# A change to a kernel

A Trainium2 kernel in raw Bass. Each change is traced through the code before it is run; then its result is given, and at the end why.

## The inputs

From the reference program:

~~~python
D_MODEL = 1024
BATCH = 1
SEQ = 256
DEPTH = 1
CHUNK = 64
N_PREV_CHUNKS = 8
HEAD_DIM = 64
N_HEADS_A = 8
REL_CLIP = 128
N_HEADS_B = 8
N_KV_B = 2
N_IDX_HEADS = 8
IDX_DIM = 64
TOPK_MAX = 256
Q_BLOCK = 128
ROPE_THETA = 500000.0
ROT_DIM = HEAD_DIM // 4
D_FF = 2816
EPS = 1e-6
WIDTH_A = N_HEADS_A * HEAD_DIM
WIDTH_B = N_HEADS_B * HEAD_DIM
WIDTH_KV_B = N_KV_B * HEAD_DIM
SPLIT_SIZES = (WIDTH_A, WIDTH_A, WIDTH_A,
               WIDTH_B, WIDTH_KV_B, WIDTH_KV_B,
               N_IDX_HEADS * IDX_DIM, IDX_DIM,
               N_IDX_HEADS,
               D_MODEL, D_MODEL)
D_IN = sum(SPLIT_SIZES)
DEPTH_2 = 4
N_MIXERS = 3
SB_HEADS = 16
SB_HEAD_DIM = D_MODEL // SB_HEADS
SB_Q_BLOCK = 128
CONV_WIDTH = 3
GLA_HEADS = 4
GLA_DK = D_MODEL // 2
GLA_DV = D_MODEL
GLA_DK_HEAD = GLA_DK // GLA_HEADS
GLA_DV_HEAD = GLA_DV // GLA_HEADS
GLA_GATE_RANK = 16
GLA_GATE_NORMALIZER = 16.0
GLA_CHUNK = 64
D_FF_2 = 4 * D_MODEL
RMS_EPS = 1e-6
_drawn_inputs = setup_inputs
def setup_inputs(seed=0):
    out = dict(first_inputs(seed))
    for name, value in second_inputs(seed + 1).items():
        if name != "x":
            out[name + "_2"] = value
    return out
def setup_inputs(seed=0):
    import zlib
    import numpy as np
    out = dict(_drawn_inputs(seed))
    spreads = {}
    factors = {'n3_g': 3.928, 'gla_b_gate_2': 3.127, 'gla_head_norm_2': 6.81}
    for name, (base, spread) in spreads.items():
        noise = np.random.default_rng([zlib.crc32(name.encode()), seed]).standard_normal(out[name].shape)
        drawn = base * np.exp(spread * noise) if base else spread * noise
        out[name] = __import__('jax').numpy.asarray(drawn.astype(out[name].dtype))
    for name, factor in factors.items():
        out[name] = (out[name] * factor).astype(out[name].dtype)
    return out
~~~

## The kernel

This version passes the check below. Parts that the changes do not touch are left out, as marked.

~~~python
from contextlib import ExitStack
import numpy as np
import concourse.bass as bass
from concourse import mybir
F32 = mybir.dt.float32
F32R = mybir.dt.float32r
ALU = mybir.AluOpType
ACT = mybir.ActivationFunctionType
AX_X = mybir.AxisListType.X
P = 128
SEQ = 256
NT = SEQ // P
D = 1024
KT = D // P
BANK = 512
PANELS = 4
PART = PANELS * BANK
EPS = 1e-6
FAR = -1.0e30
TAKEN = -3.0e38
FF1 = 2816
FF1_STEP = 256
# ... lines 23 to 27 left out
C_QB, C_QI, C_KB, C_KI, C_VB, C_WI = 0, 512, 1024, 1152, 1280, 1408
C_QA, C_KA, C_VA, C_GA, C_GB = 1536, 2048, 2560, 3072, 4096
PCOLS = 5120
ROPE_HEADS = 20
TOPK = 64
SPAN = 384
K_ID, K_ONES, K_GT, K_LT, K_LE, K_COS, K_SIN, KCOLS = 0, 128, 256, 384, 512, 576, 608, 640
ARENA = 6656
EXP_LN_SET = 6
QK_BANKS = {"mix_ab": 9, "mix_sb": 8, "mix_conv": 4, "mix_gla": 4}
def kind_is(stages, i, *kinds):
    return stages[i]["kind"] in kinds
def stage_list():
    st = []
    cnt = {}
    def add(kind, **kw):
        kw["kind"] = kind
        st.append(kw)
        return kw
    add("bound", add=None, final=False, turn=True)
    add("gated"); add("bound", add=0.5, final=False, turn=True)
    add("lin", doubles=5); add("mix_ab"); add("branch"); add("turn"); add("out")
    add("bound", add=1.0, final=False, turn=True)
    add("gated"); add("bound", add=0.5, final=True, turn=True)
    for layer in range(DEPTH2):
        add("lin", doubles=3)
        add(("mix_sb", "mix_conv", "mix_gla")[layer % 3])
        if layer % 3 == 2:
            add("turn")
        add("out"); add("bound", add="rms", final=False, turn=True)
        add("squared"); add("bound", add="rms", final=False, turn=layer < DEPTH2 - 1)
    add("store")
    run = {k: 0 for k in ("gain", "y", "xt", "x", "acc", "lin", "tr", "up", "sq", "gt", "chain",
                          "sb", "qk", "qka", "qkd", "rms", "ffn")}
    for s in st:
        s.update({"n_" + k: v for k, v in run.items()})
        kind = s["kind"]
        if kind in QK_BANKS:
# ... lines 66 to 68 left out
        if kind == "bound":
# ... lines 70 to 73 left out
            if s["add"] is not None:
                run["x"] += 1
            if s["final"]:
                run["gain"] += 1
                run["chain"] += NT
                run["x"] += 1
            if s["turn"]:
                run["gain"] += 1
                run["chain"] += 1
        if kind == "turn" or kind == "bound" and s["turn"]:
            run["tr"] += 1
            run["xt"] += 1
        if kind in ("branch", "mix_gla") or kind == "bound" and s["turn"]:
            run["y"] += 1
        if kind in ("mix_ab", "mix_sb", "mix_conv"):
            run["xt"] += 1
        if kind in ("out", "gated", "squared"):
            run["acc"] += 1
            run["ffn"] += kind != "out"
        if kind == "lin":
            run["lin"] += 2 * s["doubles"]
        elif kind == "mix_sb":
            run["sb"] += 1
        elif kind == "mix_gla":
            run["gain"] += 1
            run["chain"] += NT
        elif kind == "gated":
            run["up"] += FF1_ITERS
            run["gt"] += FF1_ITERS
        elif kind == "squared":
            run["up"] += FF2_ITERS
            run["sq"] += FF2_ITERS
    for before, s in zip(st, st[1:]):
        if before["kind"] == "turn" or before["kind"] == "bound" and before["turn"]:
            s["turns_here"] = before
    for i, s in enumerate(st):
        s["woven"] = st[i + 1] if kind_is(st, i, "lin") and kind_is(st, i + 1, "mix_conv", "mix_gla") else None
        s["norms"] = sum(b["kind"] == "bound" and b["turn"] for b in st[:i])
        s["xt"], s["xt_tr"] = s["n_xt"], s["n_tr"]
        s["y"] = s["n_y"] - (s["kind"] == "turn")
    return st, run
def constants():
    c = np.zeros((P, KCOLS), np.float32)
    p = np.arange(P)[:, None]
    f = np.arange(P)[None, :]
    c[:, K_ID:K_ID + P] = p == f
    c[:, K_ONES:K_ONES + P] = 1.0
    c[:, K_GT:K_GT + P] = p > f
    c[:, K_LT:K_LT + P] = p < f
    c[:, K_LE:K_LE + 64] = (p % 64) <= f[:, :64]
    inv = np.power(np.float32(500000.0), -np.arange(0, 16, 2, dtype=np.float32) / np.float32(16)).astype(np.float32)
    ang = (np.arange(SEQ, dtype=np.float32)[:, None] * inv[None, :]).astype(np.float32)
    cos = np.cos(ang).astype(np.float32).reshape(NT, P, 8)
    sin = np.sin(ang).astype(np.float32).reshape(NT, P, 8)
    for t in range(NT):
        c[:, K_COS + 16 * t:K_COS + 16 * t + 16] = np.concatenate([cos[t], cos[t]], 1)
        c[:, K_SIN + 16 * t:K_SIN + 16 * t + 16] = np.concatenate([-sin[t], sin[t]], 1)
    return c
def build(nc, x_in, w_parts, gains, const_in, bias_line, conv_w, gla_low, gla_up, gla_b, out):
    STAGES, TOTAL = stage_list()
    with ExitStack() as ctx:
        def sb(name, shape, dt=F32):
            return ctx.enter_context(nc.sbuf_tensor(name, shape, dt))
        def sem(name):
            return ctx.enter_context(nc.semaphore(name))
        raw = [sb(f"raw{s}", [P, PART]) for s in range(4)]
        whi = [sb(f"whi{s}", [P, PART], F32R) for s in range(4)]
        wlo = [sb(f"wlo{s}", [P, PART], F32R) for s in range(4)]
# ... lines 142 to 159 left out
        ps = ctx.enter_context(nc.psum_tensor("ps", [P, 8, BANK], F32))
        ident = const[:, K_ID:K_ID + P]
        Y = arena[:, 0:2048].rearrange("p (t d) -> p t d", t=NT)
        R = arena[:, 2048:3072].rearrange("p (t f) -> p t f", t=NT)
        H = arena[:, 3072:4096].rearrange("p (t f) -> p t f", t=NT)
        JUNK = [arena[:, 2048:3072], arena[:, 3072:4096]]
        SUM_NORM, FINAL_NORM, ROW_NORM = 0, 2, 4
        RS, NEG_RS = 7, 8
        EG = arena[:, 4096:4608].rearrange("p (t f) -> p t f", t=NT)
        BIAS = arena[:, 4608:6656].rearrange("p (h k) -> p h k", h=8)
        ROPE_A = arena[:, 3584:3904].rearrange("p (h e) -> p h e", e=16)
        ROPE_B = arena[:, 3904:4224].rearrange("p (h e) -> p h e", e=16)
        REL = [proj[:, 0, 0:384], proj[:, 0, 384:768]]
        IXS = proj[:, 0, 768:1152]
        MSK = proj[:, 1, 0:384]
        SC = [proj[:, 0, 1536:1920], proj[:, 0, 1920:2304], proj[:, 1, 384:768], proj[:, 1, 768:1152]]
        PTB = [proj[:, 1, 1536:1920], proj[:, 1, 1920:2304]] + REL
        spare = [arena[:, 4096 + SPAN * i:4096 + SPAN * (i + 1)] for i in range(6)]
        spare += [proj[:, t, 3072 + SPAN * i:3072 + SPAN * (i + 1)] for t in range(NT) for i in range(5)]
        SA, SN, SL, SW = spare[0:4], spare[4:8], spare[8:12], spare[12:16]
        B_BANKS = (1, 3, 4, 5)
        HT = arena[:, 2048:4112].rearrange("p (k n) -> p k n", k=KT)
        AC = arena[:, 4112:6160].rearrange("p (k n) -> p k n", k=KT)
        GQK = arena[:, 0:2048]
        GC = arena[:, 2048:3072]
        GL = arena[:, 3072:4096]
        GQX = arena[:, 4096:5120]
        GQI = arena[:, 5120:6144]
        LOW = arena[:, 6144:6400]
        SQUARES = arena[:, 6144:6400]
        WLOW_HI = hhi[:, 0, 0, :].rearrange("p (k n) -> p k n", n=16)
        WLOW_LO = hlo[:, 0, 0, :].rearrange("p (k n) -> p k n", n=16)
        EL = arena[:, 6400:6416]
        GKN = GQK[:, 0:1024]
        STATES = [GL, GC, proj[:, 0, 3072:4096]]
        UPDATE_BANKS = (6, 4, 6)
        GK = [proj[:, 0, 3072:3328], proj[:, 0, 3328:3840], proj[:, 0, 3840:4608], proj[:, 1, 3072:4096]]
        GKS = proj[:, 1, 4096:5120]
        GS = proj[:, 0, 4608:5120]
        def acc_tile(t):
            return ps[:, 2 * t:2 * t + 2, :].rearrange("p b n -> p (b n)")
# ... lines 201 to 241 left out
        dve_step = sem("dve_step")
# ... lines 243 to 293 left out
        state_ready = sem("state_ready")
        go_ready = sem("go_ready")
        swish_ready = sem("swish_ready")
        swish_done = sem("swish_done")
        out_done = sem("out_done")
        GAINS = TOTAL["gain"]
        def first_turned(index):
            return 1 if STAGES[index - 1]["kind"] == "mix_gla" else 0
        def last_down(down_slots):
            return [3] if down_slots == [2] else down_slots
        def more_weights(index):
            return any(s["kind"] in ("gated", "squared", "lin", "out", "branch") for s in STAGES[index + 1:])
        class Slots:
            def __init__(self):
                self.n = [0, 0, 0, 0]
            def take(self, s):
                self.n[s] += 1
                return self.n[s] - 1
        class Steps:
            def __init__(self, eng, s):
                self.eng, self.s, self.n = eng, s, 0
            def __call__(self, ins):
                self.n += 1
                ins.then_inc(self.s, 1)
                self.eng.wait_ge(self.s, self.n)
        block = ctx.enter_context(nc.Block())
        @block.sync
        def _(sp):
# ... lines 322 to 324 left out
            def load_part(s, part, n):
                if not isinstance(n, int) or n >= 1:
                    sp.wait_ge(lo_ready[s], n)
                sp.dma_start(raw[s][:], w_parts[bass.ds(part, 1), :, :].rearrange("a p n -> (a p) n")
                             ).then_inc(raw_in[s], 16)
            def load_parts(slot_ids):
                for s in slot_ids:
                    load_part(s, state["part"], slots.take(s))
                    state["part"] += 1
            def loop_parts(slot_ids, first, last):
                base, part0 = list(slots.n), state["part"]
                with sp.Fori(first, last) as i:
                    for j, s in enumerate(slot_ids):
                        load_part(s, (i - first) * len(slot_ids) + (part0 + j), (i - first) + base[s])
                for s in slot_ids:
                    slots.n[s] += last - first
                state["part"] += (last - first) * len(slot_ids)
            def load_gains(upto):
                while gains_sent[0] < min(upto, GAINS):
                    q = gains_sent[0]
                    if q >= 2:
                        sp.wait_ge(gain_used, q - 1)
                    sp.dma_start(gain[:, q % 2, :], gains[q:q + 1, :].to_broadcast([P, D])
                                 ).then_inc(gain_in[q % 2], 16)
                    gains_sent[0] += 1
            def load_ffn(down_slots, s, iters):
                load_parts([0, 1])
                load_parts([0, 1] + down_slots)
                load_gains(s["n_gain"] + 2)
                loop_parts([0, 1] + down_slots, 2, iters)
                load_parts(last_down(down_slots))
# ... lines 356 to 375 left out
        def _(act):
# ... lines 377 to 385 left out
            def split_hi(s, n):
                act.wait_ge(raw_in[s], (n + 1) * 16)
                if not isinstance(n, int) or n >= 1:
                    act.wait_ge(w_used[s], n)
                nc.scalar.activation(whi[s][:], raw[s][:], ACT.Copy).then_inc(hi_ready[s], 1)
            def split_next(ids):
                for s in ids:
                    split_hi(s, slots.take(s))
            def split_early(index):
                if more_weights(index):
                    split_next([0, 1])
            def sigmoid(g):
                step(nc.scalar.activation(g, g, ACT.Exp, scale=-1.0))
                step(nc.scalar.activation(g, g, ACT.Ln, bias=1.0))
                return nc.scalar.activation(g, g, ACT.Exp, scale=-1.0)
            def chain_log(st, c0, c1, chain):
                act.wait_ge(var_ready, chain + 1)
                nc.scalar.activation(st[:, 2, c0:c1], st[:, 1, c0:c1], ACT.Ln).then_inc(log_ready, 1)
                act.wait_ge(log_ready, chain + 1)
                nc.scalar.activation(st[:, 3, c0:c1], st[:, 2, c0:c1], ACT.Exp, scale=-0.5).then_inc(rs_ready, 1)
            def ffn(index, s, iters, gated):
                dslots = [2] if gated else [2, 3]
                up0 = s["n_up"]
                kt = 2 if gated else 4
                def hidden_hi(i):
                    act.wait_ge(ht_ready, i + (up0 + 1))
                    nc.scalar.activation(hhi[:, :, 0:kt, :], ps[:, 6:8, 0:kt * P].rearrange("p t (k n) -> p t k n", k=kt),
                                         ACT.Copy).then_inc(hhi_ready, 1)
                def activate(i, n1):
                    act.wait_ge(w_used[1], n1 + 1)
                    if gated:
                        if not isinstance(i, int) or i >= 1:
                            act.wait_ge(h_ready, i + up0)
                        for t in range(NT):
# ... lines 420 to 426 left out
                    else:
                        if not isinstance(i, int) or i >= 1:
                            act.wait_ge(h_ready, i + up0)
                        for t in range(NT):
# ... lines 431 to 433 left out
                def tile_sigmoid(t, done, after_exp, after_log):
                    after_exp(nc.scalar.activation(EG[:, t, :], ps[:, 4 + t, 0:FF1_STEP], ACT.Exp,
                                                   scale=stat[:, NEG_RS, ROW_NORM + t:ROW_NORM + t + 1]))
                    after_log(nc.scalar.activation(EG[:, t, :], EG[:, t, :], ACT.Ln, bias=1.0))
                    nc.scalar.activation(EG[:, t, :], EG[:, t, :], ACT.Exp, scale=-1.0).then_inc(done, 1)
                def body(i, n, after):
                    hidden_hi(i - 1)
                    for q in dslots:
                        split_hi(q, n[q])
                    after(0)
                    activate(i, n[1])
                    after(1)
# ... lines 446 to 461 left out
                def step_of(i, base):
                    n = {q: (i - 1) + base[q] for q in dslots}
                    n[1] = (i - 1) + (base[1] - 1)
                    body(i, n, lambda q: split_hi(q, (i - 1) + base[q]))
# ... lines 466 to 488 left out
            def lin(index, s):
                base = s["n_lin"]
                def evac(j, slot, n):
                    act.wait_ge(w_used[slot], n + 1)
                    for t in range(NT):
                        ins = nc.scalar.activation(proj[:, t, bass.ds(j * BANK, BANK)], ps[:, 3 + slot + t, :], ACT.Copy,
                                                   scale=stat[:, RS, ROW_NORM + t:ROW_NORM + t + 1])
                    ins.then_inc(lin_evac, 1)
                if s["woven"] is not None:
                    mix = s["woven"]
                    if mix["kind"] == "mix_gla":
                        act.wait_ge(small_sem, 64)
                        nc.scalar.activation(WLOW_HI, wlow[:], ACT.Copy).then_inc(wlow_hi_ready, 1)
# ... lines 502 to 531 left out
            def turned_hi(s, t, half):
                b = 2 * t + half
                act.wait_ge(tr_ready, 4 * s["xt_tr"] + b + 1)
                nc.scalar.activation(xhi[:, 4 * half:4 * half + 4, t * P:(t + 1) * P],
                                     ps[:, b, :].rearrange("p (k n) -> p k n", k=4), ACT.Copy).then_inc(xhi_ready, 1)
            def squares(t, col):
                return nc.scalar.activation(JUNK[t], x[:, t, :], ACT.Square, accum_out=stat[:, 0, col:col + 1])
            def bound(s):
# ... lines 540 to 542 left out
                    def first_tile(half):
                        if t == 1 and s["turn"]:
                            turned_hi(s, 0, half)
# ... lines 546 to 571 left out
                if s["turn"]:
                    for t in range(NT):
                        if s["add"] is not None:
                            act.wait_ge(x_ready, xs - (1 - t) * (1 + s["final"]))
                        else:
                            act.wait_ge(x_tile_in[t], 16)
# ... lines 578 to 584 left out
            def copy_t(base, b, scale=1.0, dst=None):
                act.wait_ge(qk_tr, base + b + 1)
                d = dst if dst is not None else arena[:, b * BANK:(b + 1) * BANK]
                return nc.scalar.activation(d, ps[:, b % 4, :], ACT.Copy, scale=scale).then_inc(qk_act, 1)
# ... lines 589 to 596 left out
                def exps(u):
                    act.wait_ge(nmax_ready, u + 1)
                    for t, (a, b) in enumerate(((256, 384), (0, 256))):
                        ins = nc.scalar.activation(SC[u % 4][:, a:b], SC[u % 4][:, a:b], ACT.Exp, scale=-1.0,
                                                   bias=unit_stat[:, 0, u % 4, t:t + 1],
                                                   accum_out=unit_stat[:, 1, u % 4, t:t + 1])
                    ins.then_inc(p_exp, 1)
                def pt_copy(u):
                    act.wait_ge(ptr_ready, u + 1)
                    if u >= 4:
                        act.wait_ge(pv_ready, u - 3)
                    nc.scalar.activation(PTB[u % 4], ps[:, 6 + u % 2, 0:SPAN], ACT.Copy).then_inc(pt_ready, 1)
                def o_hi(b):
                    act.wait_ge(pv_ready, 4 * b + 4)
                    nc.scalar.activation(xhi[:, 2 * b:2 * b + 2, :], ps[:, b, :].rearrange("p (k n) -> p k n", k=2),
                                         ACT.Copy).then_inc(xhi_ready, 1)
# ... lines 613 to 653 left out
            def sb_o_hi(u0, b):
                act.wait_ge(sbpv_ready, u0 + 4 * b + 4)
                nc.scalar.activation(xhi[:, 2 * b:2 * b + 2, :], ps[:, b, :].rearrange("p (k n) -> p k n", k=2),
                                     ACT.Copy).then_inc(xhi_ready, 1)
# ... lines 658 to 670 left out
            def mix_conv(s):
                for b in range(4):
                    act.wait_ge(conv_ready, b + 1)
                    nc.scalar.activation(xhi[:, 2 * b:2 * b + 2, :], AC[:, 2 * b:2 * b + 2, :], ACT.Copy).then_inc(xhi_ready, 1)
            def gla_aside(s, j):
# ... lines 676 to 688 left out
                elif j == 3:
# ... lines 690 to 697 left out
                    nc.scalar.activation(EL[:], EL[:], ACT.Exp).then_inc(gx_ready, 1)
            def mix_gla(s, turn):
                split_next([0, 1])
                act.wait_ge(lin_evac, s["n_lin"])
# ... lines 702 to 709 left out
                for t in range(NT):
                    act.wait_ge(go_ready, t + 1)
                    for h in range(4):
                        ins = nc.scalar.activation(SQUARES, acc_tile(t)[:, h * 256:(h + 1) * 256], ACT.Square,
# ... lines 714 to 751 left out
        def _(dve):
            slots = Slots()
            step = Steps(dve, dve_step)
            def split_lo(s, n):
                dve.wait_ge(hi_ready[s], n + 1)
                nc.vector.tensor_tensor(wlo[s][:], raw[s][:], whi[s][:].bitcast(F32), ALU.subtract).then_inc(lo_ready[s], 1)
            def split_next(ids):
                for s in ids:
                    split_lo(s, slots.take(s))
            def split_early(index):
                if more_weights(index):
                    split_next([0, 1])
            def rsqrt_chain(st, c0, c1, chain, width, halves=False):
                dve.wait_ge(sum_ready, chain + 1)
                if halves:
                    step(nc.vector.tensor_tensor(st[:, 0, c0:c1], st[:, 0, c0:c1], st[:, 9, c0:c1], ALU.add))
                nc.vector.tensor_scalar(st[:, 1, c0:c1], st[:, 0, c0:c1], 1.0 / width, EPS, ALU.mult, ALU.add
                                        ).then_inc(var_ready, 1)
                dve.wait_ge(rs_ready, chain + 1)
                step(nc.vector.tensor_tensor(st[:, 4, c0:c1], st[:, 3, c0:c1], st[:, 3, c0:c1], ALU.mult))
                step(nc.vector.tensor_tensor(st[:, 5, c0:c1], st[:, 4, c0:c1], st[:, 1, c0:c1], ALU.mult))
                step(nc.vector.tensor_scalar(st[:, 6, c0:c1], st[:, 5, c0:c1], -0.5, 1.5, ALU.mult, ALU.add))
                step(nc.vector.tensor_tensor(st[:, RS, c0:c1], st[:, 6, c0:c1], st[:, 3, c0:c1], ALU.mult))
            def wait_gain(q):
                dve.wait_ge(gain_in[q % 2], 16 * (q // 2 + 1))
            def turned_lo(s, t):
                for half in range(2):
                    dve.wait_ge(xhi_ready, 4 * s["xt"] + 2 * t + half + 1)
                    part = (slice(None), slice(4 * half, 4 * half + 4), slice(t * P, (t + 1) * P))
                    nc.vector.tensor_tensor(xlo[part], ps[:, 2 * t + half, :].rearrange("p (k n) -> p k n", k=4),
                                            xhi[part].bitcast(F32), ALU.subtract).then_inc(xlo_ready, 1)
# ... lines 783 to 805 left out
                    def plus_scaled_sum(cols):
                        return nc.vector.scalar_tensor_tensor(out=x[:, t, cols], in0=acc_tile(t)[:, cols], scalar=s["add"],
                                                              in1=x[:, t, cols], op0=ALU.mult, op1=ALU.add)
                    def plus_normed_sum(cols):
                        return nc.vector.scalar_tensor_tensor(out=x[:, t, cols], in0=Y[:, t, cols],
                                                              scalar=stat[:, RS, SUM_NORM + t:SUM_NORM + t + 1],
                                                              in1=x[:, t, cols], op0=ALU.mult, op1=ALU.add)
                    def normed(cols):
                        return nc.vector.scalar_tensor_tensor(out=x[:, t, cols], in0=x[:, t, cols],
                                                              scalar=stat[:, RS, FINAL_NORM + t:FINAL_NORM + t + 1],
                                                              in1=gain[:, q % 2, cols], op0=ALU.mult, op1=ALU.mult)
# ... lines 817 to 858 left out
                def hidden_lo(i):
                    dve.wait_ge(hhi_ready, i + (up0 + 1))
                    nc.vector.tensor_tensor(hlo[:, :, 0:kt, :], ps[:, 6:8, 0:kt * P].rearrange("p t (k n) -> p t k n", k=kt),
                                            hhi[:, :, 0:kt, :].bitcast(F32), ALU.subtract).then_inc(hlo_ready, 1)
                def gate_tile(t):
                    return nc.vector.scalar_tensor_tensor(out=R[:, t, 0:FF1_STEP], in0=ps[:, 4 + t, 0:FF1_STEP],
                                                          scalar=stat[:, RS, ROW_NORM + t:ROW_NORM + t + 1], in1=EG[:, t, :],
                                                          op0=ALU.mult, op1=ALU.mult)
                def up_times_gate(t):
                    return nc.vector.scalar_tensor_tensor(out=H[:, t, 0:FF1_STEP], in0=ps[:, 4 + t, FF1_STEP:2 * FF1_STEP],
                                                          scalar=stat[:, RS, ROW_NORM + t:ROW_NORM + t + 1],
                                                          in1=R[:, t, 0:FF1_STEP], op0=ALU.mult, op1=ALU.mult)
                def gate(i):
                    if not gated:
                        return
                    dve.wait_ge(sig_ready, i + (gt0 + 1))
                    for t in range(NT):
                        ins = gate_tile(t)
                    ins.then_inc(gact_ready, 1)
                    dve.wait_ge(gact_ready, i + (gt0 + 1))
                    for t in range(NT):
                        ins = up_times_gate(t)
                    ins.then_inc(h_ready, 1)
                def body(i, n, after):
                    hidden_lo(i - 1)
                    for q in dslots:
                        split_lo(q, n[q])
                    after(0)
                    gate(i)
                    after(1)
# ... lines 889 to 899 left out
                def step_of(i, base):
                    body(i, {q: (i - 1) + base[q] for q in dslots}, lambda q: split_lo(q, (i - 1) + base[q]))
# ... lines 902 to 949 left out
            def copy_t(base, b, scale=1.0, dst=None):
                dve.wait_ge(qk_tr, base + b + 1)
                d = dst if dst is not None else arena[:, b * BANK:(b + 1) * BANK]
                if scale == 1.0:
                    nc.vector.tensor_copy(d, ps[:, b % 4, :]).then_inc(qk_dve, 1)
                else:
                    nc.vector.tensor_scalar(d, ps[:, b % 4, :], scale, None, ALU.mult).then_inc(qk_dve, 1)
            def mixed_lo(s, b):
                dve.wait_ge(xhi_ready, 4 * s["n_xt"] + b + 1)
                nc.vector.tensor_tensor(xlo[:, 2 * b:2 * b + 2, :], ps[:, b, :].rearrange("p (k n) -> p k n", k=2),
                                        xhi[:, 2 * b:2 * b + 2, :].bitcast(F32), ALU.subtract).then_inc(xlo_ready, 1)
# ... lines 961 to 984 left out
                def top_round():
                    for t, (a, b) in enumerate(((256, 384), (0, 256))):
                        nc.vector.max(top8[:, t, :], IXS[:, a:b]).then_inc(dve_step, 1)
                        step.n += 1
                    for t, (a, b) in enumerate(((256, 384), (0, 256))):
                        dve.wait_ge(dve_step, step.n - 1 if t == 0 else step.n - 1)
                        nc.vector.match_replace(IXS[:, a:b], top8[:, t, :], IXS[:, a:b], TAKEN).then_inc(dve_step, 1)
                        step.n += 1
# ... lines 993 to 1006 left out
                def least(u):
                    dve.wait_ge(biased, u + 1)
                    nc.vector.tensor_reduce(unit_stat[:, 0, u % 4, 0:1], SC[u % 4][:, 256:384], AX_X, ALU.min)
                    nc.vector.tensor_reduce(unit_stat[:, 0, u % 4, 1:2], SC[u % 4][:, 0:256], AX_X, ALU.min
                                            ).then_inc(nmax_ready, 1)
# ... lines 1012 to 1044 left out
            def mix_sb(s):
# ... lines 1046 to 1049 left out
                for u in range(18):
# ... lines 1051 to 1060 left out
                    if 0 <= v < 16:
# ... lines 1062 to 1065 left out
                        nc.vector.tensor_tensor(SW[v % 4], SL[v % 4], ps[:, 6 + v % 2, 0:SPAN], ALU.subtract
                                                ).then_inc(arg_ready, 1)
                    if v >= 3 and (v - 3) % 4 == 3 and u < 18:
                        mixed_lo(s, (v - 3) // 4 - 0) if (v - 3) // 4 < 3 else None
                mixed_lo(s, 3)
            def conv_aside(s, j):
# ... lines 1072 to 1079 left out
                for pair in range(4):
                    for tap in (1, 2):
                        for k in (2 * pair, 2 * pair + 1):
# ... lines 1083 to 1087 left out
                            step.n += 1
                            if tap == 2 and k % 2 == 1:
                                continue
                            dve.wait_ge(dve_step, step.n - 1)
                dve.wait_ge(dve_step, step.n)
            def mix_conv(s):
                def pair_lo(b):
                    dve.wait_ge(xhi_ready, 4 * s["n_xt"] + b + 1)
                    nc.vector.tensor_tensor(xlo[:, 2 * b:2 * b + 2, :], AC[:, 2 * b:2 * b + 2, :],
                                            xhi[:, 2 * b:2 * b + 2, :].bitcast(F32), ALU.subtract).then_inc(xlo_ready, 1)
                for b in range(4):
                    dve.wait_ge(b_turned, b + 1)
                    nc.vector.tensor_tensor(AC[:, 2 * b:2 * b + 2, :], AC[:, 2 * b:2 * b + 2, :],
                                            ps[:, B_BANKS[b], :].rearrange("p (k n) -> p k n", k=2), ALU.mult).then_inc(conv_ready, 1)
                    if b >= 1:
                        pair_lo(b - 1)
                pair_lo(3)
            def gla_aside(s, j):
# ... lines 1106 to 1140 left out
                elif j == 4:
# ... lines 1142 to 1145 left out
                    for a in range(4):
# ... lines 1147 to 1149 left out
                        nc.vector.tensor_tensor(g, g, kt64[:, :, 0:w], ALU.mult).then_inc(qk_scaled, 1)
            def mix_gla(s, turn):
                split_next([0])
                dve.wait_ge(gs_ready, 1)
                for half in (0, 64):
                    for a in range(4):
# ... lines 1156 to 1159 left out
                        ins = nc.vector.tensor_tensor(o, i0, m, ALU.mult)
                        if not (half == 64 and a == 3):
                            step(ins)
                ins.then_inc(gs_sb, 1)
# ... lines 1164 to 1184 left out
                for t in range(NT):
# ... lines 1186 to 1188 left out
                    for h in range(4):
                        ins = nc.vector.scalar_tensor_tensor(
                            out=Y[:, t, h * 256:(h + 1) * 256], in0=acc_tile(t)[:, h * 256:(h + 1) * 256],
                            scalar=gstat[:, RS, 4 * t + h:4 * t + h + 1], in1=gain[:, q % 2, h * 256:(h + 1) * 256],
                            op0=ALU.mult, op1=ALU.mult)
                        if not (t == 1 and h == 3):
                            step(ins)
                    if t == 0:
# ... lines 1197 to 1203 left out
            for index, s in enumerate(STAGES):
# ... lines 1205 to 1225 left out
                elif kind == "mix_conv":
                    mix_conv(s)
                elif kind == "mix_gla":
                    mix_gla(s, STAGES[index + 1])
        @block.gpsimd
        def _(pool):
# ... lines 1232 to 1237 left out
            def squared(s):
                up0 = s["n_up"]
                def square(i):
                    pool.wait_ge(relu_ready, i + (s["n_sq"] + 1))
                    if not isinstance(i, int) or i >= 1:
                        pool.wait_ge(ht_ready, i + up0)
                    nc.gpsimd.tensor_tensor(H[:], R[:], R[:], ALU.mult).then_inc(h_ready, 1)
# ... lines 1245 to 1266 left out
            def mix_sb(s):
                u0 = 16 * s["n_sb"]
                causal = const[:, K_LT:K_LT + P].unsqueeze(1).to_broadcast([P, 2, P])
                def diagonal(buf):
                    return buf.rearrange("p (b n) -> p b n", n=P)[:, 0:3:2, :]
                for u in range(18):
# ... lines 1273 to 1276 left out
                    if v >= 0:
                        pool.wait_ge(w_exp, u0 + v + 1)
                        nc.gpsimd.tensor_tensor(diagonal(SW[v % 4]), diagonal(SW[v % 4]), causal, ALU.mult).then_inc(w_ready, 1)
            def mix_gla(s):
                pool.wait_ge(qk_act, s["n_qka"] + 2)
                pool.wait_ge(qk_dve, s["n_qkd"] + 2)
                pool.wait_ge(gx_ready, 1)
                nc.gpsimd.tensor_tensor(GQI, GQI, GQK[:, 0:1024], ALU.mult).then_inc(qk_pool, 1)
                pool.wait_ge(gx_ready, 7)
                nc.gpsimd.tensor_tensor(GKS, GKS, GQK[:, 1024:2048], ALU.mult).then_inc(qk_pool, 1)
                pool.wait_ge(swish_ready, 1)
                e = proj[:, :, 0:D]
                nc.gpsimd.tensor_tensor(e, e, proj[:, :, 2 * D:3 * D], ALU.mult).then_inc(swish_done, 1)
            for s in STAGES:
# ... lines 1291 to 1297 left out
                elif kind == "mix_conv":
                    pool.wait_ge(lin_evac, s["n_lin"] - 2)
                    for t in range(NT):
                        nc.gpsimd.tensor_tensor(proj[:, t, 0:D], proj[:, t, 0:D], proj[:, t, D:2 * D], ALU.mult
                                                ).then_inc(conv_in, 1)
                elif kind == "mix_gla":
                    mix_gla(s)
        @block.tensor
        def _(pe):
            slots = Slots()
            pe.wait_ge(const_sem, 16)
            def keep_clock(bank, n):
                for _ in range(n):
                    nc.tensor.transpose(ps[:, bank, SPAN:SPAN + P], ident, ident)
            def split_mm(out_ap, a_hi, a_lo, w_slot, panel, first, last):
                wh = whi[w_slot][:, panel * BANK:(panel + 1) * BANK]
                wl = wlo[w_slot][:, panel * BANK:(panel + 1) * BANK]
                nc.tensor.matmul(out_ap, a_hi, wh, start=first, stop=False)
                nc.tensor.matmul(out_ap, a_hi, wl, start=False, stop=False)
                return nc.tensor.matmul(out_ap, a_lo, wh, start=False, stop=last)
            def job(banks, slot_ids, n, pairs_of=None):
                for j, s in enumerate(slot_ids):
                    pe.wait_ge(lo_ready[s], n[s] + 1)
                    for kk in range(PANELS):
                        k = j * PANELS + kk
                        if pairs_of is not None and k % 2 == 0:
                            pe.wait_ge(xlo_ready, 4 * (pairs_of["n_xt"] - 1) + k // 2 + 1)
                        for t in range(NT):
                            ins = split_mm(ps[:, banks[t], :], xhi[:, k, t * P:(t + 1) * P], xlo[:, k, t * P:(t + 1) * P],
                                           s, kk, k == 0, k == KT - 1)
                    ins.then_inc(w_used[s], 1)
            def job_by_tile(s, banks, slot_ids, n, acc=False, tile_done=None):
                turn = s.get("turns_here") if slot_ids[0] == 0 else None
                for t in range(NT):
                    if turn is not None and t == 0:
                        turn_y(turn, 0)
                        keep_clock(6, 9)
                    for j, q in enumerate(slot_ids):
                        if t == 0:
                            pe.wait_ge(lo_ready[q], n[q] + 1)
                        for kk in range(PANELS):
                            k = j * PANELS + kk
                            if turn is not None and k % 4 == 0:
                                pe.wait_ge(xlo_ready, 4 * (s["n_xt"] - 1) + 2 * t + k // 4 + 1)
                            elif k == 0:
                                pe.wait_ge(xlo_ready, 4 * s["n_xt"])
                            ins = split_mm(ps[:, banks[t], :], xhi[:, k, t * P:(t + 1) * P], xlo[:, k, t * P:(t + 1) * P],
                                           q, kk, k == 0, k == KT - 1)
                            if turn is not None and t == 0 and k == 5:
                                turn_y(turn, 1)
                                keep_clock(6, 4)
                        if tile_done is not None and t == 0 and j == 1:
                            ins.then_inc(tile_done, 1)
                        if t == NT - 1 and not (acc and j == 1):
                            ins.then_inc(w_used[q], 1)
                    if acc:
                        ins.then_inc(acc_ready, 1)
                if acc:
                    pe.wait_ge(acc_ready, NT * (s["n_acc"] + 1))
                    pe.sem_inc(w_used[slot_ids[1]], 1)
            def wide(slot_ids, n, a_hi, a_lo, kt, first, last, bank0=0, last_sem=None):
                for j, s in enumerate(slot_ids):
                    pe.wait_ge(lo_ready[s], n[s] + 1)
                    for kk in range(2):
                        k = 2 * j + kk
                        for t in range(NT):
                            for c in range(2):
                                ins = split_mm(ps[:, bank0 + 2 * t + c, :], a_hi(t, k), a_lo(t, k), s, 2 * kk + c,
                                               first and k == 0, last and k == kt - 1)
                    ins.then_inc(w_used[s] if j + 1 < len(slot_ids) or last_sem is None else last_sem, 1)
            def ffn(s, iters, gated):
                dslots = [2] if gated else [2, 3]
                up0 = s["n_up"]
                kt = 2 if gated else 4
                def up(n):
                    job((4, 5), (0, 1), n)
                def down(i, n, first):
                    pe.wait_ge(hlo_ready, i + (up0 + 1))
                    wide(dslots, n, lambda t, k: hhi[:, t, k, :], lambda t, k: hlo[:, t, k, :], kt, first, False)
                def turn(i, last=False):
                    pe.wait_ge(h_ready, i + (up0 + 1))
                    for t in range(NT):
                        for k in range(kt):
                            ins = nc.tensor.transpose(ps[:, 6 + t, k * P:(k + 1) * P], H[:, t, k * P:(k + 1) * P], ident)
                        if last and t == 0:
                            ins.then_inc(ht_tile0, 1)
                    ins.then_inc(ht_ready, 1)
                ids = [0, 1] + dslots
                job_by_tile(s, (4, 5), (0, 1), {q: slots.take(q) for q in (0, 1)}, tile_done=up_tile0)
                keep_clock(6, 16)
                turn(0)
                n = {q: slots.take(q) for q in ids}
# ... lines 1390 to 1405 left out
                n = {q: slots.take(q) for q in dslots}
                keep_clock(4, 16)
                for t in range(NT):
                    if t == 0:
# ... lines 1410 to 1412 left out
                    for j, q in enumerate(dslots):
                        if t == 0:
                            pe.wait_ge(lo_ready[q], n[q] + 1)
                        for kk in range(2):
                            k = 2 * j + kk
                            for c in range(2):
                                ins = split_mm(ps[:, 2 * t + c, :], hhi[:, t, k, :], hlo[:, t, k, :], q, 2 * kk + c,
                                               False, k == kt - 1)
                        if t == NT - 1 and j + 1 < len(dslots):
                            ins.then_inc(w_used[q], 1)
                    ins.then_inc(acc_ready, 1)
                pe.wait_ge(acc_ready, NT * (s["n_acc"] + 1))
                pe.sem_inc(w_used[dslots[-1]], 1)
            def lin(s):
                base = s["n_lin"]
                def two(d, n, first):
                    for c in range(2):
                        if not first:
                            pe.wait_ge(lin_evac, d * 2 + (base + c - 1))
                        ids = (0, 1) if c == 0 else (2, 3)
                        if first and c == 0:
                            job_by_tile(s, (4, 5), ids, n)
                        else:
                            job((4 + 2 * c, 5 + 2 * c), ids, n)
                if s["woven"] is not None:
                    mix = s["woven"]
                    aside = conv_aside if mix["kind"] == "mix_conv" else gla_aside
                    for j in range(2 * s["doubles"]):
                        ids = (0, 1) if j % 2 == 0 else (2, 3)
                        n = {q: slots.take(q) for q in ids}
                        if j == 0:
                            job_by_tile(s, (4, 5), ids, n)
                        else:
                            if j >= 2:
                                pe.wait_ge(lin_evac, base + j - 1)
                            job((4 + 2 * (j % 2), 5 + 2 * (j % 2)), ids, n)
                        aside(mix, j)
                    return
                two(0, {q: slots.take(q) for q in range(4)}, True)
                n0 = list(slots.n)
                with pe.Fori(1, s["doubles"]) as d:
                    two(d, {q: (d - 1) + n0[q] for q in range(4)}, False)
                for q in range(4):
                    slots.n[q] += s["doubles"] - 1
            def out_layer(s, before):
                streamed = before in ("mix_conv", "mix_sb")
                first_pairs = 3 if before == "mix_sb" else 1
                if streamed:
                    pe.wait_ge(xlo_ready, 4 * (s["n_xt"] - 1) + first_pairs)
                    job((0, 2), (0, 1), {q: slots.take(q) for q in (0, 1)}, pairs_of=s)
                else:
                    job_by_tile(s, (0, 2), (0, 1), {q: slots.take(q) for q in (0, 1)})
                job_by_tile(s, (1, 3), (2, 3), {q: slots.take(q) for q in (2, 3)}, acc=True)
            def branch(s):
                pe.wait_ge(xlo_ready, 4 * (s["n_xt"] - 1) + 2)
                wide((0, 1), {q: slots.take(q) for q in (0, 1)}, lambda t, k: xhi[:, k, t * P:(t + 1) * P],
                     lambda t, k: xlo[:, k, t * P:(t + 1) * P], 4, True, True, bank0=4, last_sem=br_ready)
                pe.wait_ge(br_ready, 1)
                pe.sem_inc(w_used[1], 1)
                pe.wait_ge(xlo_ready, 4 * s["n_xt"])
                n = {q: slots.take(q) for q in (2, 3)}
                for t in range(NT):
                    for j, q in enumerate((2, 3)):
                        if t == 0:
                            pe.wait_ge(lo_ready[q], n[q] + 1)
                        for kk in range(2):
                            k = 4 + 2 * j + kk
                            for c in range(2):
                                ins = split_mm(ps[:, 2 * t + c, :], xhi[:, k, t * P:(t + 1) * P], xlo[:, k, t * P:(t + 1) * P],
                                               q, 2 * kk + c, k == 4, k == KT - 1)
                        if t == NT - 1 and j == 0:
                            ins.then_inc(w_used[q], 1)
                    ins.then_inc(br_tile, 1)
                pe.wait_ge(br_tile, NT)
                pe.sem_inc(w_used[3], 1)
            def turn_y(s, t):
                for half in range(2):
                    pe.wait_ge(y_ready, 4 * s["y"] + 2 * t + half + 1)
                    for k in range(4):
                        f = (4 * half + k) * P
                        ins = nc.tensor.transpose(ps[:, 2 * t + half, k * P:(k + 1) * P], Y[:, t, f:f + P], ident)
                    ins.then_inc(tr_ready, 1)
# ... lines 1495 to 1511 left out
            def wait_tiles(s, nb):
                pe.wait_ge(qk_act, s["n_qka"] + (nb + 1) // 2)
                pe.wait_ge(qk_dve, s["n_qkd"] + nb // 2)
            def tile_of(i):
                return arena[:, i * 256:(i + 1) * 256]
            def mix_ab(s):
                jobs0 = s["n_lin"] - 10
                columns = [P * j for j in range(10)] + [C_QA + P * j for j in range(8)]
                def before(b):
                    if b == 0:
                        pe.wait_ge(rope_done, NT)
                    if b == 5:
                        pe.wait_ge(lin_evac, jobs0 + 5)
                nb = turn_tiles(s, columns, before)
                wait_tiles(s, nb)
                def scores(bank, q, k, r):
                    qt, kt = tile_of(q)[64 * r:64 * r + 64, :], tile_of(k)[64 * r:64 * r + 64, :]
                    nc.tensor.matmul(ps[:, bank, 0:256], qt[:, P:2 * P], kt, start=True, stop=True)
                    return nc.tensor.matmul(ps[:, bank, 256:384], qt[:, 0:P], kt[:, 0:P], start=True, stop=True)
                pe.wait_ge(lin_evac, s["n_lin"])
                keep_clock(3, 6)
                for h in range(8):
                    if h >= 4:
                        pe.wait_ge(ix_relu, h - 3)
                        keep_clock(3, 2)
                    scores(4 + h % 4, 4 + h // 2, 9, h % 2).then_inc(ix_ready, 1)
                pe.wait_ge(ix_relu, 8)
                keep_clock(3, 8)
                for u in range(20):
                    if u < 16:
# ... lines 1542 to 1549 left out
                    if 0 <= v < 16:
                        bank = 6 + v % 2
                        if v >= 2:
                            pe.wait_ge(pt_ready, v - 1)
                        keep_clock(bank, 3)
                        pe.wait_ge(p_ready, 2 * v + 2)
                        nc.tensor.transpose(ps[:, bank, 0:128], SC[v % 4][:, 256:384], ident)
# ... lines 1557 to 1559 left out
                    if v < 0:
                        keep_clock(3, 10)
                    if v >= 0:
                        if v < 12:
                            keep_clock(3, 3)
                        pe.wait_ge(pt_ready, v + 1)
                        c = C_VA + 64 * v if v < 8 else C_VB + 64 * (v % 2)
# ... lines 1567 to 1571 left out
            def mix_sb(s):
# ... lines 1573 to 1576 left out
                pe.wait_ge(lin_evac, s["n_lin"])
                keep_clock(3, 4)
                gt, ones = const[:, K_GT:K_GT + P], const[:, K_ONES:K_ONES + P]
                for u in range(20):
                    if u < 16:
# ... lines 1582 to 1588 left out
                        if u < 2:
                            keep_clock(3, 10)
                    v = u - 2
                    if 0 <= v < 16:
# ... lines 1593 to 1608 left out
            def conv_aside(s, j):
                if j == 4:
                    pe.wait_ge(conv_in, NT)
                    turn_tiles(s, [P * k for k in range(8)])
            def mix_conv(s):
                wait_tiles(s, 4)
                for b in range(4):
                    if b % 2 == 0:
                        pe.wait_ge(lin_evac, s["n_lin"] - 1 + b // 2)
                    for j in range(2):
                        for t in range(NT):
                            c = 2 * D + (2 * b + j) * P
                            ins = nc.tensor.transpose(ps[:, B_BANKS[b], j * 256 + t * P:j * 256 + (t + 1) * P],
                                                      proj[:, t, c:c + P], ident)
                    ins.then_inc(b_turned, 1)
# ... lines 1624 to 1648 left out
            def mix_gla(s):
                pe.wait_ge(qk_scaled, 5)
                pe.wait_ge(lin_evac, s["n_lin"] - 1)
                for h in range(4):
                    for n in range(4):
# ... lines 1654 to 1658 left out
                        if n % 2 == 2 - 1:
                            keep_clock(5, 1)
                ins.then_inc(gs_ready, 1)
                pe.wait_ge(qk_pool, 2)
# ... lines 1663 to 1667 left out
                def head(n, h):
                    t, half = n // 2, 64 * (n % 2)
                    return (ps[half:half + 64, 2 * t + h // 2, (h % 2) * 256:(h % 2 + 1) * 256],
                            proj[half:half + 64, t, D + h * 256:D + (h + 1) * 256])
                def update(n):
                    half = 64 * (n % 2)
                    for h in range(4):
                        ins = nc.tensor.matmul(ps[:, UPDATE_BANKS[n] + h // 2, (h % 2) * 256:(h % 2 + 1) * 256],
                                               GKN[half:half + 64, (2 * h + n // 2) * P:(2 * h + n // 2 + 1) * P], head(n, h)[1],
                                               start=True, stop=True)
                    ins.then_inc(upd_ready, 1)
                def within(n):
                    half = 64 * (n % 2)
                    for h in range(4):
                        o, v = head(n, h)
                        nc.tensor.matmul(o, GS[half:half + 64, (2 * h + n // 2) * 64:(2 * h + n // 2 + 1) * 64], v,
                                         start=(h % 2 == 0), stop=(n == 0 and h % 2 == 1))
                def from_state(n):
                    pe.wait_ge(state_ready, n)
                    for h in range(4):
                        ins = nc.tensor.matmul(head(n, h)[0], GQI[:, (4 * h + n) * 64:(4 * h + n + 1) * 64],
                                               STATES[n - 1][:, h * 256:(h + 1) * 256], start=False, stop=(h % 2 == 1))
                    return ins
                wait_tiles(s, 4)
                keep_clock(5, 10)
                pe.wait_ge(kn_sb, 2)
                update(0)
                keep_clock(5, 6)
                pe.wait_ge(gs_sb, 1)
                within(0)
                update(1)
                within(1)
                pe.wait_ge(state_ready, 1)
                update(2)
                within(2)
                within(3)
                from_state(1).then_inc(go_ready, 1)
                from_state(2)
                from_state(3).then_inc(go_ready, 1)
            for index, s in enumerate(STAGES):
                kind = s["kind"]
                if kind == "gated":
                    ffn(s, FF1_ITERS, True)
                elif kind == "squared":
                    ffn(s, FF2_ITERS, False)
                elif kind == "lin":
                    lin(s)
                elif kind == "out":
                    out_layer(s, STAGES[index - 1]["kind"])
                elif kind == "branch":
                    branch(s)
                elif kind == "mix_ab":
                    mix_ab(s)
                elif kind == "mix_sb":
                    mix_sb(s)
                elif kind == "mix_conv":
                    mix_conv(s)
                elif kind == "mix_gla":
                    mix_gla(s)
def tall(w, cols):
    n = w.shape[1] // cols
    return w.reshape(2, PANELS, P, n, cols).transpose(3, 0, 2, 1, 4).reshape(n * 2, P, PANELS * cols)
def flat(w):
    return w.reshape(w.shape[0] // 256, 2, P, D).transpose(0, 2, 1, 3).reshape(-1, P, 2 * D)
def kernel(x, n1_g, ffn1_w_in, ffn1_w_out, n2_g, w_in, rel_bias, w_branch_a, w_branch_b, w_out, n3_g,
           ffn2_w_in, ffn2_w_out, nf_g, norm_gains_2, sb_w_qkv_2, sb_w_o_2, conv_w_in_2, conv_w_2,
           conv_w_out_2, gla_w_in_2, gla_w_gate_up_2, gla_b_gate_2, gla_head_norm_2, gla_w_o_2,
# ... lines 1735 to 1737 left out
    def up_ahead(u, d):
        both = np.concatenate([u[1:], d[:-1]], 1).reshape(-1, P, PART)
        return np.concatenate([u[0], both, d[-1]], 0)
    def gated_parts(wi, wo):
        gate, up = wi[:, :FF1], wi[:, FF1:]
        both = np.concatenate([gate.reshape(D, FF1_ITERS, 1, FF1_STEP), up.reshape(D, FF1_ITERS, 1, FF1_STEP)], 2)
        u = tall(both.reshape(D, FF1_ITERS * BANK), BANK).reshape(FF1_ITERS, 2, P, PART)
        return up_ahead(u, flat(wo).reshape(FF1_ITERS, 1, P, PART))
    def squared_parts(wi, wo):
        u = tall(wi, BANK).reshape(FF2_ITERS, 2, P, PART)
        return up_ahead(u, flat(wo).reshape(FF2_ITERS, 2, P, PART))
# ... lines 1749 to 1779 left out
    for name, a in arrays.items():
        a = np.ascontiguousarray(a)
        feeds["in_" + name] = a
        aps.append(nc.dram_tensor("in_" + name, a.shape, mybir.dt.from_np(a.dtype), kind="ExternalInput").ap())
    out = nc.dram_tensor("out_0", (SEQ, D), F32, kind="ExternalOutput").ap()
# ... lines 1785 to 1788 left out
~~~

## The check

Each version is built for the chip and then run in the instruction-level simulator with its race detector on. The run must end, and the outputs must be finite and agree with the reference within bounds. A version can fail by a data race, a semaphore race, a deadlock, NaN or inf, wrong values, a read of memory that it has not written, or a refusal by the build. The simulator fills memory that was never written with NaN and refuses most reads of bytes that still belong to an earlier tile. The race detector takes semaphore waits and drains, with what follows from them, as order. Queue order serves between TensorE's matmuls and transposes, except in the row-tile case below; on another engine it does not order a compute instruction's write after an earlier compute instruction's read, whatever the distance. It also counts as data races, when nothing orders them, two engines on one PSUM bank and 32-partition quadrant, reads included; two matmuls from different row tiles of one tiling mode into one bank and quadrant; and two Pool instructions in which different Q7 cores both read or both write the same 16 partitions, the cores being counted from each operand's start partition. A wait on an engine's compute instruction covers its earlier compute instructions. Most reads of SBUF or PSUM bytes last written under another tensor's name are refused, padding included.

## Change 1, to the kernel above

~~~diff
--- before.py
+++ after.py
@@ -1330,6 +1330,8 @@
                 turn = s.get("turns_here") if slot_ids[0] == 0 else None
                 for t in range(NT):
                     if turn is not None and t == 0:
+                        if turn["kind"] == "turn" or turn["final"]:
+                            keep_clock(6, 16)
                         turn_y(turn, 0)
                         keep_clock(6, 9)
                     for j, q in enumerate(slot_ids):
@@ -1458,6 +1460,7 @@
                 streamed = before in ("mix_conv", "mix_sb")
                 first_pairs = 3 if before == "mix_sb" else 1
                 if streamed:
+                    keep_clock(6, 10)
                     pe.wait_ge(xlo_ready, 4 * (s["n_xt"] - 1) + first_pairs)
                     job((0, 2), (0, 1), {q: slots.take(q) for q in (0, 1)}, pairs_of=s)
                 else:
@@ -1700,8 +1703,8 @@
                 pe.wait_ge(state_ready, 1)
                 update(2)
                 within(2)
+                from_state(1).then_inc(go_ready, 1)
                 within(3)
-                from_state(1).then_inc(go_ready, 1)
                 from_state(2)
                 from_state(3).then_inc(go_ready, 1)
             for index, s in enumerate(STAGES):
~~~

### Trace

1. Hunks in diff order.
 - `job_by_tile`: `keep_clock(6, 16)` is added before `turn_y(turn, 0)` when the turning stage is a "turn" or a final bound. It makes 16 PE transposes into bank 6, columns 384 to 511, all partitions.
 - `out_layer`, streamed case: `keep_clock(6, 10)` before the `xlo_ready` wait, same columns.
 - `mix_gla` (PE): `from_state(1)` with its `go_ready` increment moves ahead of `within(3)`. It touches banks 0 and 1 against 2 and 3, plus GQI, GL, GS and proj.

2. Operand legality: `ident` is SBUF fp32, waited for through `const_sem`. The output is 128 fp32 columns in one bank. No PSUM accumulation group is open in bank 6 at either new place, so cleared bits harm nothing.

3. Reordered `mix_gla`. `from_state(1)` waits `state_ready` 1, already waited before `update(2)`. It adds into partitions 64 to 127 of banks 0 and 1, begun by `within(1)`. `within(3)` starts in banks 2 and 3, so its bit clearing cannot touch banks 0 and 1. Both halves of tile 0 (n = 0, 1) are issued by then, so `go_ready` 1 still means a complete tile 0.

4. Does an earlier `go_ready` 1 release a write over bytes still read? The DVE later writes Y tile 0, arena 0:1024, which is GKN. Its last reader is `update(2)`, issued before `from_state(1)`, so the increment covers it. `within(3)` is no longer covered by `go_ready` 1, but it reads GS (proj tile 0, 4608:5120) and proj tile 1, 1024:2048. ACT writes SQUARES, arena 6144:6400. GQI ends at 6144. Y tile 1 waits for `go_ready` 2. In the printed lines no overwrite meets `within(3)`.

5. Row tiles: `within(3)` contracts rows 64 to 127 into partitions 64 to 127 of banks 2 and 3; `within(2)` uses rows 0 to 63 and partitions 0 to 63. Their quadrants differ. `from_state` contracts 128 rows, another tiling mode. This closes.

6. Streamed out after `mix_conv`: the last lin job, j = 5, fills banks 6 and 7. At b = 2, PE waits `lin_evac` for `n_lin - 1 + 1`, i.e. all evacuations. B_BANKS are 1, 3, 4, 5. Bank 6 is idle.

7. Streamed out after `mix_sb`: for v = 14 the DVE reads bank 6, then increments `arg_ready`, followed by `w_exp` and the Pool's `w_ready`. The PE lines that consume the weights are left out, but the products need data downstream of that read. `mixed_lo` reads banks 0 to 3. No fault is visible.

8. First hunk, final bound, then lin: bank 6 was last read by the ACT and DVE splits into `hhi` and `hlo`; the last down product depends on their results (its exact wait is left out). The bound reads banks 0 to 3.

9. First hunk, gla turn, then out: `update(2)` writes banks 6 and 7. The DVE turns them into state 3, and `from_state(3)` waits `state_ready` 3. That closes it.

10. First hunk, branch, turn, out. `branch` calls `wide(..., bank0=4, last_sem=br_ready)`. Outputs go to `bank0 + 2 * t + c`: tile 0 to banks 4 and 5, tile 1 to 6 and 7. Another engine must read bank 6 after `br_ready` 1 to form Y. What does PE wait for afterwards? Its own `br_ready` 1, `xlo_ready` 4 * n_xt, `lo_ready` of slots 2 and 3, then `br_tile` 2, its own increment. The turn stage has no PE code. The next PE work is `keep_clock(6, 16)`.

11. Before the change, bank 6 was touched only after `turn_y(turn, 0)`, whose `y_ready` waits cover tile 0, halves 0 and 1. That wait carried the order against the branch reader; it now comes after the writes. `xlo_ready` counts mixer splits, and `lo_ready[2]`, `lo_ready[3]` count weight splits needed by the second product. Nothing printed shows either following the bank 6 read. The reader's lines are left out, so a late split could in principle supply the order, though such a split would delay the second half for no visible reason.

12. Consequence: PE writes bank 6, columns 384:512, while the reader may be taking tile 1's branch sum. That is one bank and quadrant on two engines, and could also replace unread values. The Trainium skill's page on PSUM says such an overlap raises `PSUM_COLLISION`, with wrong reads.

13. Ranking: the reorder and the streamed fillers hold. The filler ahead of the `y_ready` wait after `branch` lacks a visible order with the reader of bank 6. The forecast is a data race there, with the unseen evacuation order as the remaining doubt.

Verdict before the run: it fails with a data race (chance of passing: 33 in 100).

### Result

The version failed with a data race.

~~~text
PsumBankConflict: PSUM bank conflict (core 0): PE WRITE(ps) and the earlier DVE READ(ps) both use PSUM bank 6, partitions 0-31, and nothing orders them: the earlier instruction is DVE instruction #283 and engine PE is only synchronized with DVE instructions through #279.
Prior Instruction I-3202 : DVE TensorTensor wait:S[dve_step]>=59 out=[dt.float32@arena_set+1024:[[6656, 128], [1, 1024]]] in=[dt.float32@ps_set+3072:[[4096, 128], [1, 1024]], dt.float32@proj_set+8192:[[10240, 128], [1, 1024]]] op=AluOpType.mult  update:S[dve_step]++1
Current Instruction I-6229 :  PE Matmult out=[dt.float32@ps_set+3456:[[4096, 128], [1, 128]]] in=[dt.float32@const_set:[[640, 128], [1, 128]], dt.float32@const_set:[[640, 128], [1, 128]]] start_tensor_calc=True stop_tensor_calc=True is_transpose=True tile_size=(128, 128) tile_position=(0, 0) 
~~~

## Trying a fix

Steps 10 to 12 found this: DVE #283 reads 1024 columns from ps+3072, banks 6 and 7, into arena+1024, Y tile 1. PE filler I-6229 at ps+3456 knows DVE only through #279. The filler needs the `y_ready` order first; waiting in `branch` spares the other callers.

~~~diff
--- before.py
+++ after.py
@@ -1489,4 +1489,5 @@
                 pe.wait_ge(br_tile, NT)
                 pe.sem_inc(w_used[3], 1)
+                pe.wait_ge(y_ready, 4 * s["y"] + 2)
             def turn_y(s, t):
                 for half in range(2):
~~~

For the branch stage `s["y"]` equals the following turn's `y`, so the new wait has the value that `turn_y(turn, 0)` reaches before the old `keep_clock(6, 9)`, which passed on the same columns. Both slot releases precede it and PE has no work in the turn stage, so no deadlock should appear. The risk is a later fault this one hid, in the GLA reorder or a streamed filler, where some readers are left out. Chance of passing: 87 in 100.

The patched version passed the check.

The run confirms that the wait at the end of `branch` orders the filler behind the branch read; the patched version was not run on a chip. It cures the fault at some cost: after `branch` the 16 fillers no longer run during the wait for `y_ready`, and half 0's transposes now wait for count 2 as well. The GLA reorder and the other fillers passed along with it, none tested alone. The DVE lines that raise `y_ready` are left out; the pass shows that the count `4 * s["y"] + 2` follows the read of bank 6.

## Why change 1 failed

The check's rule decides: accesses by two engines to one bank and quadrant need an order, reads included. The Trainium skill's PSUM page makes simultaneous access a hardware collision with wrong reads. Before the change, the `y_ready` waits in `turn_y(turn, 0)` stood ahead of the first filler. A chip has no order here either, and the filler could also overwrite unread columns 384 to 511.

The trace in hindsight. The trace's forecast was right. Steps 10 and 11 decided it, and both hold. Step 11 left open whether an unseen weight split supplied the order; the message settles that it did not. Steps 7, 8 and 9 rested partly on left-out consumers, waits and DVE lines. The patched version keeps those fillers and the `from_state(1)` reorder, and passes in the simulator. The trace named no second fault, and none showed once the first was gone.

To carry over. When a clock-keeping transpose is placed ahead of a wait, check for each kind of preceding stage which other engine last read or wrote its PSUM bank, and whether a wait still before the transpose follows that access.
